# A change to a kernel

A Trainium2 kernel in Tile for eight cores. Each change is traced through the code before it is run; then its result is given, and at the end why.

## The inputs

From the reference program:

~~~python
D_MODEL = 1024
BATCH = 1
SEQ = 1024
DEPTH = 1
N_META = 16
SSM_WIDTH = 1024
SSM_GROUP = 16
SSM_GROUPS = SSM_WIDTH // SSM_GROUP
SSM_STATE = 64
DT_MIN = 1e-3
DT_MAX = 1e-1
HGRN_WIDTH = 1024
HGRN_HEAD_DIM = 128
HGRN_HEADS = HGRN_WIDTH // HGRN_HEAD_DIM
HGRN_CHUNK = 16
D_FF = 2816
CONV_WIDTH = 3
EPS = 1e-6
IN_COLS = SSM_WIDTH + 4 * HGRN_WIDTH + 2 * D_MODEL
kernel_name = 'hybrid_s5_hgrn2_gated_merge_block'
_drawn_inputs = setup_float32
def setup_float32(seed: int = 0) -> dict:
    key = jax.random.key(0)
    ks = jax.random.split(key, 24)
    f32 = jnp.float32
    def nrm(k, shape, scale):
        return jax.random.normal(k, shape, f32) * scale
    n_idx = jnp.arange(SSM_STATE, dtype=f32)
    return {
        'x': nrm(ks[0], (BATCH, SEQ, D_MODEL), 1.0),
        'meta_tokens': nrm(ks[1], (N_META, D_MODEL), 1.0),
        'mix_norm_g': 1.0 + nrm(ks[2], (DEPTH, D_MODEL), 0.02),
        'w_in': nrm(ks[3], (DEPTH, D_MODEL, IN_COLS), D_MODEL ** -0.5),
        'ssm_lambda_re': -0.5 + nrm(ks[4], (DEPTH, SSM_GROUPS, SSM_STATE), 0.01),
        'ssm_lambda_im': math.pi * n_idx + nrm(ks[5], (DEPTH, SSM_GROUPS, SSM_STATE), 0.01),
        'ssm_log_dt': jax.random.uniform(ks[6], (DEPTH, SSM_GROUPS), f32, math.log(DT_MIN), math.log(DT_MAX)),
        'ssm_b_re': nrm(ks[7], (DEPTH, SSM_GROUPS, SSM_STATE, SSM_GROUP), (2 * SSM_GROUP) ** -0.5),
        'ssm_b_im': nrm(ks[8], (DEPTH, SSM_GROUPS, SSM_STATE, SSM_GROUP), (2 * SSM_GROUP) ** -0.5),
        'ssm_c_re': nrm(ks[9], (DEPTH, SSM_GROUPS, SSM_GROUP, SSM_STATE), SSM_STATE ** -0.5),
        'ssm_c_im': nrm(ks[10], (DEPTH, SSM_GROUPS, SSM_GROUP, SSM_STATE), SSM_STATE ** -0.5),
        'ssm_d': nrm(ks[11], (DEPTH, SSM_WIDTH), 1.0),
        'ssm_w_glu': nrm(ks[12], (DEPTH, SSM_WIDTH, SSM_WIDTH), SSM_WIDTH ** -0.5),
        'w_ssm_proj': nrm(ks[13], (DEPTH, SSM_WIDTH, D_MODEL), SSM_WIDTH ** -0.5),
        'hgrn_lb_logits': nrm(ks[14], (DEPTH + 1, HGRN_WIDTH), 0.1),
        'hgrn_norm_g': 1.0 + nrm(ks[15], (DEPTH, HGRN_HEAD_DIM), 0.02),
        'w_hgrn_proj': nrm(ks[16], (DEPTH, HGRN_WIDTH, D_MODEL), HGRN_WIDTH ** -0.5),
        'w_out': nrm(ks[17], (DEPTH, D_MODEL, D_MODEL), D_MODEL ** -0.5),
        'ffn_norm_g': 1.0 + nrm(ks[18], (DEPTH, D_MODEL), 0.02),
        'w_up': nrm(ks[19], (DEPTH, D_MODEL, 2 * D_FF), D_MODEL ** -0.5),
        'conv_w': nrm(ks[20], (DEPTH, CONV_WIDTH, 2 * D_FF), CONV_WIDTH ** -0.5),
        'conv_b': nrm(ks[21], (DEPTH, 2 * D_FF), 0.01),
        'w_down': nrm(ks[22], (DEPTH, D_FF, D_MODEL), D_FF ** -0.5),
        'final_norm_g': 1.0 + nrm(ks[23], (D_MODEL,), 0.02),
    }
def setup_float32(seed=0):
    import zlib
    import numpy as np
    out = dict(_drawn_inputs(seed))
    spreads = {}
    factors = {'mix_norm_g': 3.572,
     'ssm_lambda_re': 64.0,
     'ssm_lambda_im': 25.256,
     'ssm_log_dt': 25.84,
     'ssm_b_re': 36.152,
     'ssm_b_im': 35.768,
     'ssm_c_re': 35.968,
     'ssm_c_im': 35.872,
     'hgrn_norm_g': 8.0,
     'ffn_norm_g': 12.265,
     'conv_b': 23.195,
     'final_norm_g': 8.447}
    for name, (base, spread) in spreads.items():
        noise = np.random.default_rng([zlib.crc32(name.encode()), seed]).standard_normal(out[name].shape)
        drawn = base * np.exp(spread * noise) if base else spread * noise
        out[name] = __import__('jax').numpy.asarray(drawn.astype(out[name].dtype))
    for name, factor in factors.items():
        out[name] = (out[name] * factor).astype(out[name].dtype)
    return out
def setup_inputs():
    return {k: jnp.asarray(v).astype(jnp.bfloat16) for k, v in setup_float32(0).items()}
~~~

## The kernel

This version passes the check below.

~~~python
import math
import ml_dtypes
import numpy as np
import concourse.bass as bass
from concourse import mybir
from concourse.kernels.custom_comms import mesh
AF = mybir.ActivationFunctionType
ALU = mybir.AluOpType
F32 = mybir.dt.float32
BF = mybir.dt.bfloat16
MULT, ADD, SUB = ALU.mult, ALU.add, ALU.subtract
CORES = ("core_a", "core_b", "hbm")
NT = 1040
EPS = 1e-6
MAGIC = 12582912.0
TWO_PI = 2.0 * math.pi
GROUPS = [list(range(8))]
CH = [(0, 272), (272, 656), (656, 1040)]
TRIPLES = [(0, 3), (3, 6), (6, 8)]
def input_shard_spec():
    return {
        "ssm_lambda_re": (None, CORES, None),
        "ssm_lambda_im": (None, CORES, None),
        "ssm_log_dt": (None, CORES),
        "ssm_b_re": (None, CORES, None, None),
        "ssm_b_im": (None, CORES, None, None),
        "ssm_c_re": (None, CORES, None, None),
        "ssm_c_im": (None, CORES, None, None),
        "ssm_d": (None, CORES),
        "hgrn_lb_logits": (None, CORES),
    }
def _constants():
    f = np.zeros((128, 144), np.float32)
    f[:, 0:9] = np.arange(9)
    f[:64, 9:13] = [0.25, 0.5, 0.25, 0.5]
    f[64:, 9:13] = [0.0, 0.25, 0.5, 0.75]
    f[:, 13:143] = np.arange(130)
    b = np.zeros((128, 416), np.float32)
    i = np.arange(128)
    b[i, i] = 1.0
    b[i, 128 + (7 - i // 16) * 16 + i % 16] = 1.0
    s, t = np.meshgrid(i, i, indexing="ij")
    b[:, 256:384] = (s // 32 == t // 32) & (s <= t)
    b[i, 384 + i % 32] = 1.0
    return f, b.astype(ml_dtypes.bfloat16)
def kernel(tc, ins, outs):
    nc = tc.nc
    V, A, G, T, S = nc.vector, nc.scalar, nc.gpsimd, nc.tensor, nc.sync
    out = outs[0]
    pid = S.partition_id()
    pidv = V.partition_id()
    cf_np, cb_np = _constants()
    cf_d = nc.inline_tensor(cf_np, name="cst_f")
    cb_d = nc.inline_tensor(cb_np, name="cst_b")
    loads = []
    def wload(dst, src):
        d = S.dma_start(out=dst, in_=src)
        if len(loads) >= 2:
            tc.add_manual_dep(
                d.ins,
                loads[-2].ins.name,
                mybir.DependencyInfo(mybir.DependencyClass.Sync, mybir.DependencyReason.DATA),
                reason="limit loads in flight",
            )
        loads.append(d)
        return d
    keep = tc.alloc_tile_pool(name="keep", bufs=1)
    psum = tc.alloc_tile_pool(name="psum", bufs=3, space=bass.MemoryType.PSUM)
    psumf = tc.alloc_tile_pool(name="psumf", bufs=3, space=bass.MemoryType.PSUM)
    psumg = tc.alloc_tile_pool(name="psumg", bufs=2, space=bass.MemoryType.PSUM)
    arena = tc.alloc_tile_pool(name="arena", bufs=1)
    W_, X_, A_ = 0, 65536, 113152
    offs_ = {}
    def region(base, items):
        for name, size in items:
            offs_[name] = base
            base += (size + 31) // 32 * 32
        return base
    region(W_, [("wglu", 16384), ("wsp", 16384), ("whp", 16384), ("wout", 16384)])
    region(W_, [("dn1", 8192), ("dn2", 8192), ("dn3", 8192), ("dn4", 8192), ("dn5", 8192), ("dn0", 8192)])
    region(
        W_ + 49152,
        [("sm", 640), ("bt", 2048), ("P", 1152), ("r4", 1152), ("w4", 1152), ("CC", 1024), ("B01", 1024)]
        + [("xa", 4096), ("xb", 4096)],
    )
    offs_["Tm"], offs_["XT"], offs_["U"] = offs_["bt"], offs_["xa"], offs_["xb"]
    region(
        W_ + 49152,
        [("hid", 5632), ("cv0", 1024), ("cv1", 1024), ("cv2", 1024), ("sl0", 512), ("sl1", 512), ("sl2", 512)]
        + [("ss", 32)],
    )
    region(X_, [("xT", 16640), ("xg", 16640)] + [(f"wA{i}", 2048) for i in range(7)])
    region(X_, [("up0", 8192), ("up1", 8192)])
    region(offs_["wA5"], [("ya", 2080), ("sgm0", 800), ("sgm1", 800)])
    region(offs_["xg"], [("up2", 8192), ("up3", 8192)])
    region(X_, [("every", 16384)])
    e_ = region(offs_["wA0"], [("sendA", 6240)])
    region(e_, [("gB", 2048), ("ot", 2048), ("junk0", 1024), ("junk1", 1024)])
    e_ = region(
        A_,
        [("sq1", 6272), ("sinT", 2080), ("cosT", 2080), ("M12", 4608), ("BZ", 3840), ("X", 2048)]
        + [("Wc", 2080), ("Ws", 2080), ("sel", 4096)],
    )
    region(offs_["sq1"], [("va0", 1568), ("vb0", 1568), ("va1", 1568), ("vb1", 1568)])
    offs_["smask"] = offs_["Wc"]
    end_a = region(
        e_,
        [("rstd", 4160), ("fsg", 4160), ("kvx", 4032), ("lf", 4352), ("cum", 4160), ("cc", 4160), ("qz", 2080), ("kraw", 2080)]
        + [("vt", 2304), ("kk_", 2304), ("ma", 4608), ("mb", 4608), ("sq0", 6144), ("uT", 2112), ("dg", 768)]
        + [("mk", 288), ("u9", 288), ("bR", 256), ("bI", 256), ("crow", 512), ("vrow", 256), ("lr", 32), ("li", 32)]
        + [("ld", 32), ("dsk", 256), ("dt8", 32), ("tau8", 64), ("cwr", 512), ("em", 160), ("rho", 128)]
        + [("rst", 64), ("msb", 64)],
    )
    for alias, name in (
        [("u130", "lf"), ("rt", "cum"), ("rt2", "cc"), ("oT", "ma"), ("ors", "mb"), ("sendB", "qz"), ("Yg", "kraw")]
    ):
        offs_[alias] = offs_[name]
    region(offs_["sq0"], [("kt", 2080), ("qt", 2080)])
    offs_["kvs"] = offs_["fsg"]
    region(offs_["fsg"], [("eq", 2080), ("ek", 2080)])
    region(offs_["lf"], [("sc", 2304), ("sp0", 1024), ("sp1", 1024)])
    offs_["sgs"], offs_["ogz"] = offs_["cum"], offs_["qz"]
    region(offs_["cc"], [("ogs", 2080), ("osq", 2080)])
    region(offs_["uT"], [("gz0", 1024), ("gz1", 1024)])
    end_b = region(
        A_,
        [(f"up{j}", 8192) for j in (4, 5, 6)]
        + [("m1", 4608)]
        + [(f"up{j}", 8192) for j in (7, 8, 9, 10)]
        + [("mg", 2080), ("h2", 4160), ("h2b", 2048), ("hsq", 2080), ("z2", 2080)]
        + [("m20", 1568), ("m21", 1568), ("r2", 544)],
    )
    class _Arena:
        def __init__(self):
            self.turn = {}
        def tile(self, shape, dtype, name, tag=None, bufs=1):
            key = name
            if bufs > 1:
                n = self.turn.get(name, 0)
                self.turn[name] = n + 1
                key = f"{name}{n % bufs}"
            return arena.tile(shape, dtype, name=f"t_{key}", tag=f"{key}_{len(self.turn)}_{self.uid()}", offset=offs_[key])
        def uid(self):
            self.turn["_"] = self.turn.get("_", 0) + 1
            return self.turn["_"]
    pa = wb = fin = pb = _Arena()
    def ps(dtype=F32):
        if dtype == F32:
            return psum.tile([128, 512], F32, tag="ps", name="ps")
        return psum.tile([128, 1024], BF, tag="ps", name="psb")
    phase = [0, [], []]
    def act(ph, o, i, func, **kw):
        assert ph >= phase[0]
        if ph > phase[0]:
            phase[:] = [ph, [], phase[1]]
        ins_ = A.preload_act_table_set(func) if isinstance(func, str) else A.activation(o, i, func, **kw)
        for before in phase[2]:
            tc.add_manual_dep(
                ins_.ins,
                before,
                mybir.DependencyInfo(mybir.DependencyClass.NoSync, mybir.DependencyReason.DATA),
                reason="function table order",
            )
        if isinstance(func, str):
            phase[2] = phase[2] + [ins_.ins.name]
        phase[1].append(ins_.ins.name)
        return ins_
    def pg():
        return psumg.tile([128, 512], F32, tag="pg", name="pg")
    def pf(dtype=F32):
        if dtype == F32:
            return psumf.tile([128, 512], F32, tag="pf", name="pf")
        return psumf.tile([128, 1024], BF, tag="pf", name="pfb")
    cf = keep.tile([128, 144], F32, name="cf")
    cb = keep.tile([128, 416], BF, name="cb")
    lr = pa.tile([128, 8], BF, name="lr")
    li = pa.tile([128, 8], BF, name="li")
    ld = pa.tile([128, 8], BF, name="ld")
    dsk = pa.tile([128, 128], BF, name="dsk")
    bR = pa.tile([128, 8, 16], BF, name="bR")
    bI = pa.tile([128, 8, 16], BF, name="bI")
    crow = pa.tile([128, 2, 2, 64], BF, name="crow")
    vrow = pa.tile([19, 128], BF, name="vrow")
    xT = pa.tile([128, 8, NT], BF, name="xT")
    wA = [pa.tile([128, 8, 128], BF, name=f"wA{i}") for i in range(7)]
    wv = ins["w_in"][0].rearrange("(k p) (i c) -> p k i c", p=128, i=7)
    def load_wa(i):
        S.dma_start(out=wA[i][:], in_=wv[:, :, i, bass.ds(pid * 128, 128)])
    def load_x(lo, hi):
        S.dma_start_transpose(xT[:, :, lo:hi], ins["x"][0, lo - 16 : hi - 16, :])
    S.dma_start_transpose(xT[:, :, 0:16], ins["meta_tokens"][:, :])
    G.dma_start(out=ld[:], in_=ins["ssm_log_dt"][:, :].to_broadcast([128, 8]))
    for t_, n_ in ((li, "ssm_lambda_im"), (lr, "ssm_lambda_re")):
        for h in range(2):
            G.dma_start(out=t_[64 * h : 64 * h + 64, :], in_=ins[n_][0].rearrange("g n -> n g"))
    G.dma_start(out=vrow[0:8, :], in_=ins["mix_norm_g"].rearrange("o (k p) -> (o k) p", p=128))
    A.dma_start(out=cb[:], in_=cb_d[:, :])
    A.dma_start(out=cf[:], in_=cf_d[:, :])
    for h in range(2):
        A.dma_start(out=bR[64 * h : 64 * h + 64, :, :], in_=ins["ssm_b_re"][0].rearrange("g n h -> n g h"))
        A.dma_start(out=bI[64 * h : 64 * h + 64, :, :], in_=ins["ssm_b_im"][0].rearrange("g n h -> n g h"))
    for r, n_ in ((0, "ssm_c_re"), (1, "ssm_c_im")):
        G.dma_start(
            out=crow[:, r],
            in_=ins[n_][0].rearrange("g h n -> (g h) n").unsqueeze(1).to_broadcast([128, 2, 64]),
        )
    G.dma_start(out=dsk[:], in_=ins["ssm_d"][:, :].to_broadcast([128, 128]))
    G.dma_start(out=vrow[8:16, :], in_=ins["ffn_norm_g"].rearrange("o (k p) -> (o k) p", p=128))
    G.dma_start(out=vrow[16:17, :], in_=ins["hgrn_norm_g"][:, :])
    G.dma_start(out=vrow[17:19, :], in_=ins["hgrn_lb_logits"][:, :])
    load_x(16, 272)
    load_wa(2)
    load_x(272, 656)
    load_wa(1)
    load_x(656, 1040)
    for i in (0, 3, 5, 6, 4):
        load_wa(i)
    cwr = pa.tile([128, 2, 128], BF, name="cwr")
    S.dma_start(out=cwr[0:88, 0, :], in_=ins["conv_w"][0, 0:2, :].rearrange("j (m p) -> (j m) p", p=128))
    S.dma_start(out=cwr[0:44, 1, :], in_=ins["conv_w"][0, 2, :].rearrange("(m p) -> m p", p=128))
    S.dma_start(out=cwr[44:88, 1, :], in_=ins["conv_b"][0].rearrange("(m p) -> m p", p=128))
    ident, anti, bmask, esel = cb[:, 0:128], cb[:, 128:256], cb[:, 256:384], cb[:, 384:416]
    wglu = wb.tile([128, 8, 1024], BF, name="wglu")
    wsp = wb.tile([128, 8, 1024], BF, name="wsp")
    whp = wb.tile([128, 8, 1024], BF, name="whp")
    for t_, n_ in ((wglu, "ssm_w_glu"), (wsp, "w_ssm_proj"), (whp, "w_hgrn_proj")):
        v_ = ins[n_][0].rearrange("(k p) c -> p k c", p=128)
        for h in range(2):
            wload(t_[:, 4 * h : 4 * h + 4, :], v_[:, 4 * h : 4 * h + 4, :])
    up_t = {}
    upv = ins["w_up"][0].rearrange("(k p) (u c) -> p k u c", p=128, u=2)
    def load_up(pool, j):
        t_ = pool.tile([128, 8, 2, 256], BF, name=f"up{j}")
        for u in range(2):
            wload(t_[:, :, u, :], upv[:, :, u, 256 * j : 256 * j + 256])
        up_t[j] = t_
    ones = keep.tile([128, 128], BF, name="ones")
    V.memset(ones[:], 1.0 / 1024)
    ones_v = keep.tile([128, 128], BF, name="ones_v")
    V.memset(ones_v[:], 1.0 / 128)
    halfpi = keep.tile([128, 1], F32, name="halfpi")
    V.memset(halfpi[:], 1.570796)
    epsb = keep.tile([128, 1], F32, name="epsb")
    V.memset(epsb[:], EPS)
    onesq = keep.tile([128, 128], BF, name="onesq")
    V.memset(onesq[:], 1.0)
    mhalf = keep.tile([128, 1], F32, name="mhalf")
    G.memset(mhalf[:], -0.5)
    pv = ps(BF)
    T.transpose(pv[:, 0:8], vrow[0:8, :], ident[0:8, 0:8])
    vecs = keep.tile([128, 8], F32, name="vecs")
    V.tensor_copy(vecs[:], pv[:, 0:8])
    sm = pa.tile([128, 20, 8], F32, name="sm")
    def q_(i):
        return sm[:, i, :]
    dt8 = pa.tile([128, 8], F32, name="dt8")
    act(0, None, None, "natural_log_exp_and_others")
    act(0, dt8[:], ld[:], AF.Exp)
    V.tensor_mul(q_(0), lr[:], dt8[:])
    u9 = pa.tile([128, 8, 9], F32, name="u9")
    kio, offs, cio = cf[:, 0:9], cf[:, 9:13], cf[:, 13:143]
    kb = kio.unsqueeze(1).to_broadcast([128, 8, 9])
    mk = pa.tile([128, 8, 9], F32, name="mk")
    V.tensor_tensor(mk[:], q_(0).unsqueeze(2).to_broadcast([128, 8, 9]), kb, MULT)
    act(0, mk[:], mk[:], AF.Exp)
    V.tensor_mul(q_(1), li[:], dt8[:])
    V.tensor_scalar(q_(2), q_(1), 1.0 / TWO_PI, MAGIC, MULT, ADD)
    V.tensor_scalar(q_(2), q_(2), MAGIC, None, SUB)
    V.scalar_tensor_tensor(q_(3), q_(2), -6.28125, q_(1), MULT, ADD)
    V.scalar_tensor_tensor(q_(3), q_(2), -0.0019350051879882812, q_(3), MULT, ADD)
    V.scalar_tensor_tensor(q_(3), q_(2), -3.0199159819e-7, q_(3), MULT, ADD)
    V.tensor_scalar(q_(3), q_(3), 3.1415925, -3.1415925, ALU.min, ALU.max)
    act(1, None, None, "silu_and_others")
    act(1, q_(6), q_(0), AF.Tanh, scale=0.5)
    act(1, q_(4), q_(3), AF.Sin)
    act(1, q_(5), q_(3), AF.Sin, scale=0.5)
    V.tensor_scalar(q_(7), q_(6), -1.0, 1.0, MULT, ADD)
    V.reciprocal(q_(7), q_(7))
    V.scalar_tensor_tensor(q_(8), q_(6), 2.0, q_(7), MULT, MULT)
    V.scalar_tensor_tensor(q_(9), q_(5), -2.0, q_(5), MULT, MULT)
    V.scalar_tensor_tensor(q_(10), q_(9), 1.0, q_(8), ADD, MULT)
    V.tensor_add(q_(10), q_(10), q_(9))
    V.scalar_tensor_tensor(q_(11), q_(8), 1.0, q_(4), ADD, MULT)
    V.tensor_mul(q_(12), lr[:], lr[:])
    V.tensor_mul(q_(13), li[:], li[:])
    V.tensor_add(q_(12), q_(12), q_(13))
    V.reciprocal(q_(12), q_(12))
    V.tensor_mul(q_(14), q_(10), lr[:])
    V.tensor_mul(q_(15), q_(11), li[:])
    V.tensor_add(q_(14), q_(14), q_(15))
    V.tensor_mul(q_(14), q_(14), q_(12))
    V.tensor_mul(q_(16), q_(11), lr[:])
    V.tensor_mul(q_(17), q_(10), li[:])
    V.tensor_sub(q_(16), q_(16), q_(17))
    V.tensor_mul(q_(16), q_(16), q_(12))
    V.tensor_scalar(q_(18), q_(3), 1.0 / TWO_PI, None, MULT)
    xg = pa.tile([128, 8, NT], BF, name="xg")
    rstd = pa.tile([128, NT], F32, name="rstd")
    rst = pa.tile([128, 9], F32, name="rst")
    msb = pa.tile([128, 9], F32, name="msb")
    uT = pa.tile([128, NT], BF, name="uT")
    qz = pa.tile([128, NT], BF, name="qz")
    fsg = pa.tile([128, NT], F32, name="fsg")
    def mm_proj(i, lo, hi, bank=None):
        p_ = (bank or pg)()
        for k in range(8):
            T.matmul(p_[:, 0 : hi - lo], lhsT=wA[i][:, k, :], rhs=xg[:, k, lo:hi], start=k == 0, stop=k == 7)
        return p_[:, 0 : hi - lo]
    def blk(b):
        return (16 + 128 * b, 128) if b < 8 else (0, 16)
    BLOCKS = [(8, 0, 1), (2, 3, 4), (5, 6, 7)]
    def x_gain(ci):
        lo, hi = CH[ci]
        for k in range(8):
            V.tensor_scalar(xg[:, k, lo:hi], xT[:, k, lo:hi], vecs[:, k : k + 1], None, MULT)
    def x_norm(ci):
        lo, hi = CH[ci]
        n = hi - lo
        sq = pa.tile([128, 8, 384], BF, name=f"sq{ci % 2}")
        A.activation(sq[:, 0:5, 0:n], xT[:, 0:5, lo:hi], AF.Square)
        V.tensor_mul(sq[:, 5:8, 0:n], xT[:, 5:8, lo:hi], xT[:, 5:8, lo:hi])
        p_ = ps()
        for b in BLOCKS[ci]:
            c0, m = blk(b)
            for k in range(8):
                T.matmul(
                    p_[0:m, b : b + 1], lhsT=sq[:, k, c0 - lo : c0 - lo + m], rhs=ones[:, 0:1], start=k == 0, stop=k == 7
                )
        dg = pa.tile([128, 3, 128], BF, name="dg")
        p2 = ps()
        pieces = [(0, 2, 128), (8, 9, 16)] if ci == 0 else [(BLOCKS[ci][0], BLOCKS[ci][2] + 1, 128)]
        for b0, b1, m in pieces:
            V.tensor_scalar(msb[0:m, b0:b1], p_[0:m, b0:b1], EPS, None, ADD)
            G.tensor_tensor(rst[0:m, b0:b1], msb[0:m, b0:b1], mhalf[0:m].to_broadcast([m, b1 - b0]), ALU.pow)
        for j, b in enumerate(BLOCKS[ci]):
            c0, m = blk(b)
            V.tensor_scalar(dg[0:m, j, 0:m], ident[0:m, 0:m], rst[0:m, b : b + 1], None, MULT)
            T.matmul(p2[:, c0 - lo : c0 - lo + m], lhsT=onesq[0:m, :], rhs=dg[0:m, j, 0:m], start=True, stop=True)
        A.activation(rstd[:, lo:hi], p2[:, 0:n], AF.Copy)
    x_gain(0)
    x_norm(0)
    pend = [(i, mm_proj(i, *CH[0])) for i in (2, 1)]
    def evac_fq(ci):
        lo, hi = CH[ci]
        V.tensor_mul(fsg[:, lo:hi], pend[0][1], rstd[:, lo:hi])
        V.tensor_mul(qz[:, lo:hi], pend[1][1], rstd[:, lo:hi])
    evac_fq(0)
    def x_chunk(ci):
        x_gain(ci)
        x_norm(ci)
        pend[:] = [(i, mm_proj(i, *CH[ci])) for i in (2, 1)]
        evac_fq(ci)
    V.tensor_tensor(u9[:], q_(18).unsqueeze(2).to_broadcast([128, 8, 9]), kb, MULT)
    w4 = pa.tile([128, 4, 72], F32, name="w4")
    r4 = pa.tile([128, 4, 72], F32, name="r4")
    V.tensor_tensor(
        w4[:],
        u9[:].rearrange("p g k -> p (g k)").unsqueeze(1).to_broadcast([128, 4, 72]),
        offs.unsqueeze(2).to_broadcast([128, 4, 72]),
        ADD,
    )
    V.tensor_scalar(r4[:], w4[:], MAGIC, None, ADD)
    V.scalar_tensor_tensor(w4[:], r4[:], MAGIC, w4[:], SUB, SUB)
    act(1, r4[:], w4[:], AF.Sin, scale=-6.283184)
    x_chunk(1)
    P = pa.tile([128, 4, 8, 9], F32, name="P")
    V.tensor_tensor(
        P[:].rearrange("p v g k -> p v (g k)"),
        r4[:],
        mk[:].rearrange("p g k -> p (g k)").unsqueeze(1).to_broadcast([128, 4, 72]),
        MULT,
    )
    tau8 = pa.tile([128, 2, 8], F32, name="tau8")
    V.tensor_scalar(tau8[:, 0, :], q_(18), 8.0, MAGIC, MULT, ADD)
    V.tensor_scalar(tau8[:, 0, :], tau8[:, 0, :], MAGIC, None, SUB)
    V.scalar_tensor_tensor(tau8[:, 1, :], q_(18), 8.0, tau8[:, 0, :], MULT, SUB)
    u130 = pa.tile([128, 8, 130], F32, name="u130", tag="big0")
    G.tensor_tensor(
        u130[:],
        tau8[:, 1, :].unsqueeze(2).to_broadcast([128, 8, 130]),
        cio.unsqueeze(1).to_broadcast([128, 8, 130]),
        MULT,
    )
    rt = pa.tile([128, 8, 130], F32, name="rt", tag="big1")
    rt2 = pa.tile([128, 8, 130], F32, name="rt2", tag="big2")
    sinT = pa.tile([128, 8, 130], BF, name="sinT")
    cosT = pa.tile([128, 8, 130], BF, name="cosT")
    V.tensor_scalar(rt[:], u130[:], MAGIC, None, ADD)
    V.scalar_tensor_tensor(rt[:], rt[:], MAGIC, u130[:], SUB, SUB)
    act(1, sinT[:], rt[:], AF.Sin, scale=-6.283184)
    A.activation(rt2[:], rt[:], AF.Abs)
    act(1, cosT[:], rt2[:], AF.Sin, scale=-6.283184, bias=halfpi[:])
    x_chunk(2)
    for lo, hi in CH:
        V.tensor_mul(uT[:, lo:hi], mm_proj(0, lo, hi, pf), rstd[:, lo:hi])
    xown = keep.tile([128, 8, 130], BF, name="xown")
    V.tensor_copy(xown[:], xT[:, :, bass.ds(pidv * 128 + 14, 130)])
    for j in range(2):
        load_up(pa, j)
    pc = ps(BF)
    for r in range(2):
        T.transpose(pc[:, 128 * r : 128 * r + 128], crow[:, r].rearrange("p d n -> p (d n)"), ident)
    CC = pa.tile([128, 2, 8, 16], F32, name="CC")
    A.activation(CC[:].rearrange("p r g h -> p (r g h)"), pc[:, 0:256], AF.Copy)
    M12 = pa.tile([128, 2, 8, 9, 16], BF, name="M12")
    def m_mats(m, va, vb, op):
        ma = pa.tile([128, 8, 9, 16], F32, name="ma", tag="mtmp2")
        mb = pa.tile([128, 8, 9, 16], F32, name="mb", tag="mtmp3")
        for t_, vi, r in ((ma, va, 0), (mb, vb, 1)):
            G.tensor_tensor(
                t_[:],
                P[:, vi].unsqueeze(3).to_broadcast([128, 8, 9, 16]),
                CC[:, r].unsqueeze(2).to_broadcast([128, 8, 9, 16]),
                MULT,
            )
        return G.tensor_tensor(M12[:, m], ma[:], mb[:], op)
    m_mats(0, 2, 3, ADD)
    bt = pa.tile([128, 4, 128], F32, name="bt")
    B01 = pa.tile([128, 2, 8, 16], F32, name="B01")
    def b3(i):
        return bt[:, i, :].rearrange("p (g h) -> p g h", h=16)
    crb = q_(14).unsqueeze(2).to_broadcast([128, 8, 16])
    cib = q_(16).unsqueeze(2).to_broadcast([128, 8, 16])
    V.tensor_tensor(b3(0), bR[:], crb, MULT)
    V.tensor_tensor(b3(1), bI[:], cib, MULT)
    V.tensor_sub(B01[:, 0], b3(0), b3(1))
    V.tensor_tensor(b3(2), bI[:], crb, MULT)
    V.tensor_tensor(b3(3), bR[:], cib, MULT)
    V.tensor_add(B01[:, 1], b3(2), b3(3))
    sel = pa.tile([128, 2, 8, 128], BF, name="sel")
    G.memset(sel[:], 0.0)
    G.tensor_copy(
        sel[:].rearrange("p b j (jj h) -> p b (j jj) h", h=16)[:, :, ::9, :],
        esel.rearrange("p (b h) -> p b h", b=2).unsqueeze(2).to_broadcast([128, 2, 8, 16]),
    )
    BZ = pa.tile([128, 8, 15, 16], BF, name="BZ")
    G.memset(BZ[:], 0.0)
    smask = pa.tile([128, NT], BF, name="smask")
    G.memset(smask[:], 1.0)
    G.memset(smask[:, 0:1], 0.0)
    G.memset(smask[:, 16:NT].rearrange("p (c t) -> p c t", t=32)[:, :, 0:1], 0.0)
    X = pa.tile([128, 8, 8, 16], BF, name="X")
    xa = pa.tile([128, 8, 8, 16], F32, name="xa", tag="mtmp0")
    xb = pa.tile([128, 8, 8, 16], F32, name="xb", tag="mtmp1")
    for t_, vi in ((xa, 0), (xb, 1)):
        V.tensor_tensor(
            t_[:, :, 0:8, :],
            P[:, vi, :, 0:8].unsqueeze(3).to_broadcast([128, 8, 8, 16]),
            B01[:, vi].unsqueeze(2).to_broadcast([128, 8, 8, 16]),
            MULT,
        )
    V.tensor_add(X[:], xa[:, :, 0:8, :], xb[:, :, 0:8, :])
    tc.hold_ready_signals(GROUPS, behind=m_mats(1, 3, 2, SUB).ins)
    pv2 = ps(BF)
    T.transpose(pv2[:, 0:19], vrow[:, :], ident[0:19, 0:19])
    vec2 = keep.tile([128, 19], F32, name="vec2")
    V.tensor_copy(vec2[:], pv2[:, 0:19])
    lbd = keep.tile([128, 4], F32, name="lbd")
    V.tensor_sub(lbd[:, 0:1], vec2[:, 17:18], vec2[:, 18:19])
    ghalf = vec2[:, 16:17]
    pcw = ps(BF)
    for h in range(2):
        T.transpose(pcw[:, 88 * h : 88 * h + 88], cwr[0:88, h, :], ident[0:88, 0:88])
    cw = keep.tile([128, 4, 44], F32, name="cw")
    V.tensor_copy(cw[:].rearrange("p a b -> p (a b)"), pcw[:, 0:176])
    act(1, lbd[:, 1:2], lbd[:, 0:1], AF.Tanh, scale=0.5)
    V.tensor_scalar(lbd[:, 2:3], lbd[:, 1:2], -0.25, 0.25, MULT, ADD)
    V.tensor_scalar(lbd[:, 3:4], lbd[:, 1:2], 0.25, 0.75, MULT, ADD)
    act(1, fsg[:], fsg[:], AF.Tanh, scale=0.5)
    lf = pa.tile([128, NT], F32, name="lf")
    act(2, None, None, "natural_log_exp_and_others")
    act(2, lf[:], fsg[:], AF.Ln, scale=lbd[:, 2:3], bias=lbd[:, 3:4])
    cum = pa.tile([128, NT], F32, name="cum")
    V.tensor_tensor_scan(cum[:], smask[:], lf[:], 0.0, MULT, ADD)
    kraw = pa.tile([128, NT], BF, name="kraw")
    V.tensor_scalar(kraw[:], fsg[:], -1.0, 1.0, MULT, ADD)
    cumx = cum[:, 16:NT].rearrange("p (c t) -> p c t", t=32)
    cc = pa.tile([128, NT], F32, name="cc", tag="big5")
    V.tensor_scalar(cc[:, 0:16], cum[:, 0:16], cum[:, 7:8], None, SUB)
    V.tensor_tensor(
        cc[:, 16:NT].rearrange("p (c t) -> p c t", t=32), cumx, cumx[:, :, 15:16].to_broadcast([128, 32, 32]), SUB
    )
    em = pa.tile([128, 33], F32, name="em")
    rho = pa.tile([128, 32], F32, name="rho")
    V.tensor_sub(em[:, 0:1], cum[:, 15:16], cum[:, 7:8])
    V.tensor_sub(em[:, 1:33].unsqueeze(2), cumx[:, :, 31:32], cumx[:, :, 15:16])
    V.tensor_add(rho[:].unsqueeze(2), cumx[:, :, 15:16], em[:, 0:32].unsqueeze(2))
    act(2, rho[:], rho[:], AF.Exp)
    eq = pa.tile([128, NT], BF, name="eq", tag="big1")
    ek = pa.tile([128, NT], BF, name="ek", tag="big2")
    act(2, ek[:], cc[:], AF.Exp, scale=-1.0)
    act(2, eq[:], cc[:], AF.Exp)
    kt = pa.tile([128, NT], BF, name="kt")
    qt = pa.tile([128, NT], BF, name="qt")
    V.scalar_tensor_tensor(kt[:], kraw[:], lbd[:, 2:3], ek[:], MULT, MULT)
    V.tensor_mul(qt[:], qz[:], eq[:])
    pk = ps(BF)
    for b in range(8):
        T.transpose(pk[:, 128 * b : 128 * b + 128], kt[:, 16 + 128 * b : 144 + 128 * b], ident)
    pk2 = ps(BF)
    T.transpose(pk2[0:16, 0:128], kt[:, 0:16], ident)
    kk_ = pa.tile([128, 9, 128], BF, name="kk_")
    A.activation(kk_[:, 0:8, :].rearrange("p b d -> p (b d)"), pk[:], AF.Copy)
    A.activation(kk_[0:16, 8, :], pk2[0:16, 0:128], AF.Copy)
    vt = pa.tile([128, 9, 128], BF, name="vt")
    for b0 in range(0, 9, 4):
        p_ = pg()
        b1 = min(b0 + 4, 9)
        for b in range(b0, b1):
            c0, m = blk(b)
            for k in range(8):
                T.matmul(
                    p_[0:m, 128 * (b - b0) : 128 * (b - b0) + 128],
                    lhsT=xg[:, k, c0 : c0 + m],
                    rhs=wA[3][:, k, :],
                    start=k == 0,
                    stop=k == 7,
                )
        for b in range(b0, b1):
            m = blk(b)[1]
            A.activation(
                vt[0:m, b, :], p_[0:m, 128 * (b - b0) : 128 * (b - b0) + 128], AF.Copy, scale=rst[0:m, b : b + 1]
            )
    sc = pa.tile([128, 9, 128], BF, name="sc")
    for hf in range(2):
        p_ = ps()
        for b in range(4 * hf, 4 * hf + 4):
            sl = slice(16 + 128 * b, 144 + 128 * b)
            T.matmul(p_[:, 128 * (b % 4) : 128 * (b % 4) + 128], lhsT=kt[:, sl], rhs=qt[:, sl], start=True, stop=True)
        V.tensor_tensor(
            sc[:, 4 * hf : 4 * hf + 4, :],
            p_[:].rearrange("p (b t) -> p b t", b=4),
            bmask.unsqueeze(1).to_broadcast([128, 4, 128]),
            MULT,
        )
    p_ = ps()
    T.matmul(p_[0:16, 0:16], lhsT=kt[:, 0:16], rhs=qt[:, 0:16], start=True, stop=True)
    V.tensor_tensor(sc[0:16, 8, 0:16], p_[0:16, 0:16], bmask[0:16, 0:16], MULT)
    oT = pa.tile([128, NT], F32, name="oT", tag="big0")
    pO = ps()
    T.matmul(pO[:, 0:16], lhsT=vt[0:16, 8, :], rhs=sc[0:16, 8, 0:16], start=True, stop=True)
    A.activation(oT[:, 0:16], pO[:, 0:16], AF.Copy)
    pK = ps()
    T.matmul(pK[:, 0:128], lhsT=kk_[0:16, 8, :], rhs=vt[0:16, 8, :], start=True, stop=True)
    sgs = pa.tile([128, 8, 128], F32, name="sgs")
    A.activation(sgs[:, 0, :], pK[:, 0:128], AF.Copy)
    kvs = pa.tile([128, 32, 128], BF, name="kvs")
    kv4 = kvs[:].rearrange("p (b a) d -> p a b d", a=4)
    for hf in range(2):
        for a in range(4):
            kv = ps()
            for bb in range(4):
                b = 4 * hf + bb
                T.matmul(
                    kv[:, 128 * bb : 128 * bb + 128],
                    lhsT=kk_[32 * a : 32 * a + 32, b, :],
                    rhs=vt[32 * a : 32 * a + 32, b, :],
                    start=True,
                    stop=True,
                )
            A.activation(kv4[:, a, 4 * hf : 4 * hf + 4, :], kv[:].rearrange("p (b d) -> p b d", b=4), AF.Copy)
    for b in range(8):
        if b % 4 == 0:
            pO = ps()
        o = 128 * (b % 4)
        T.matmul(pO[:, o : o + 128], lhsT=vt[:, b, :], rhs=sc[:, b, :], start=b % 4 == 0, stop=False, skip_group_check=True)
        for a in range(4):
            c = 4 * b + a
            if c == 31:
                break
            nx = sgs[:, (c + 1) % 8, :]
            V.scalar_tensor_tensor(nx, sgs[:, c % 8, :], rho[:, c : c + 1], kvs[:, c, :], MULT, ADD)
        sp = pa.tile([128, 4, 128], BF, name="sp", bufs=2)
        G.tensor_tensor(
            sp[:],
            sgs[:, 4 * (b % 2) : 4 * (b % 2) + 4, :],
            rho[:, 4 * b : 4 * b + 4].unsqueeze(2).to_broadcast([128, 4, 128]),
            MULT,
        )
        for a in range(4):
            T.matmul(
                pO[:, o + 32 * a : o + 32 * a + 32],
                lhsT=sp[:, a, :],
                rhs=qt[:, 16 + 128 * b + 32 * a : 48 + 128 * b + 32 * a],
                start=False,
                stop=b % 4 == 3 and a == 3,
                skip_group_check=True,
            )
        if b % 4 == 3:
            h0 = 16 + 512 * (b // 4)
            A.activation(oT[:, h0 : h0 + 512], pO[:], AF.Copy)
    px = pf(BF)
    for g in range(8):
        T.transpose(px[:, 128 * g : 128 * g + 128], X[:, g].rearrange("p k h -> p (k h)"), ident)
    XT = pa.tile([128, 2, 8, 2, 64], BF, name="XT")
    px4 = px[:].rearrange("p (g r n) -> p g r n", g=8, r=2)
    A.activation(XT[:, 0], px4, AF.Copy)
    V.tensor_copy(XT[:, 1, :, 0, :], px4[:, :, 1, :])
    V.tensor_scalar(XT[:, 1, :, 1, :], px4[:, :, 0, :], -1.0, None, MULT)
    Tm = pa.tile([128, 8, 128], BF, name="Tm")
    G.tensor_tensor(
        Tm[:].rearrange("p g (j h) -> p g j h", h=16),
        anti.rearrange("p (j h) -> p j h", h=16).unsqueeze(1).to_broadcast([128, 8, 8, 16]),
        dsk[:].rearrange("p (g h) -> p g h", h=16).unsqueeze(2).to_broadcast([128, 8, 8, 16]),
        MULT,
    )
    for hf in range(2):
        p_ = pf()
        for gg in range(4):
            g = 4 * hf + gg
            for kk in range(7, -1, -1):
                j = 7 - kk
                T.matmul(
                    p_[:, 128 * gg + 16 * j : 128 * gg + 128],
                    lhsT=BZ[:, g, 7 - kk : 15 - kk, :].rearrange("p k h -> p (k h)"),
                    rhs=M12[:, 0, g, 0 : kk + 1, :].rearrange("p k h -> p (k h)"),
                    start=kk == 7,
                    stop=kk == 0,
                    skip_group_check=True,
                )
        Th = Tm[:, 4 * hf : 4 * hf + 4, :].rearrange("p g c -> p (g c)")
        V.tensor_add(Th, Th, p_[:])
    U = pa.tile([128, 8, 130], BF, name="U")
    for a in range(4):
        p_ = pf()
        for b in range(2):
            for kk in range(8):
                T.matmul(
                    p_[:, 130 * b : 130 * b + 130],
                    lhsT=sel[32 * a : 32 * a + 32, b, kk, :],
                    rhs=uT[32 * a : 32 * a + 32, :].rearrange("p (c j) -> p c j", j=8)[:, :, 7 - kk],
                    start=kk == 0,
                    stop=kk == 7,
                )
        A.activation(U[:, 2 * a : 2 * a + 2, :].rearrange("p b c -> p (b c)"), p_[:, 0:260], AF.Copy)
    Wc = pa.tile([128, 8, 130], BF, name="Wc")
    Ws = pa.tile([128, 8, 130], BF, name="Ws")
    G.memset(Wc[:, :, 0:1], 0.0)
    G.memset(Ws[:, :, 0:1], 0.0)
    Yg = pa.tile([128, 8, 130], BF, name="Yg")
    for g0, g1 in TRIPLES:
        n = (g1 - g0) * 130
        pV, pW = pf(), pf()
        for g in range(g0, g1):
            o = 130 * (g - g0)
            T.matmul(pV[:, o : o + 130], lhsT=XT[:, 0, g].rearrange("p r n -> p (r n)"), rhs=U[:, g, :], start=True, stop=True)
            T.matmul(pW[:, o : o + 130], lhsT=XT[:, 1, g].rearrange("p r n -> p (r n)"), rhs=U[:, g, :], start=True, stop=True)
        va = pa.tile([128, 390], F32, name="va", tag="va", bufs=2)
        vb = pa.tile([128, 390], F32, name="vb", tag="vb", bufs=2)
        V.tensor_mul(va[:, 0:n], pV[:, 0:n], cosT[:, g0:g1, :].rearrange("p g c -> p (g c)"))
        V.tensor_mul(vb[:, 0:n], pW[:, 0:n], sinT[:, g0:g1, :].rearrange("p g c -> p (g c)"))
        V.tensor_add(va[:, 0:n], va[:, 0:n], vb[:, 0:n])
        for g in range(g0, g1):
            o = 130 * (g - g0)
            V.tensor_tensor_scan(
                vb[:, o : o + 130], mk[:, g, 8:9].to_broadcast([128, 130]), va[:, o : o + 130], 0.0, MULT, ADD
            )
        vb3 = vb[:, 0:n].rearrange("p (g c) -> p g c", c=130)[:, :, 0:129]
        G.tensor_tensor(Wc[:, g0:g1, 1:130], vb3, cosT[:, g0:g1, 0:129], MULT)
        G.tensor_tensor(Ws[:, g0:g1, 1:130], vb3, sinT[:, g0:g1, 0:129], MULT)
    sendA = pa.tile([128, 8, 3, 130], BF, name="sendA")
    sendB = pa.tile([128, 8, 130], BF, name="sendB")
    for g0, g1 in TRIPLES:
        n = (g1 - g0) * 130
        pY = pf()
        for g in range(g0, g1):
            o = 130 * (g - g0)
            T.matmul(pY[:, o : o + 130], lhsT=Tm[:, g, :], rhs=U[:, g, :], start=True, stop=False)
            T.matmul(pY[:, o : o + 130], lhsT=M12[:, 0, g, 1:9, :].rearrange("p k h -> p (k h)"), rhs=Wc[:, g, :], start=False, stop=False)
            T.matmul(pY[:, o : o + 130], lhsT=M12[:, 1, g, 1:9, :].rearrange("p k h -> p (k h)"), rhs=Ws[:, g, :], start=False, stop=True)
        act(3, Yg[:, g0:g1, :].rearrange("p g c -> p (g c)"), pY[:, 0:n], AF.Gelu_apprx_tanh)
    ysend = sendA[:, :, 0, 2:130].rearrange("p s (t i) -> p i s t", i=8)
    for a in range(4):
        p_ = pf()
        for b in range(2):
            for g in range(8):
                T.matmul(
                    p_[:, 130 * b : 130 * b + 130],
                    lhsT=sel[32 * a : 32 * a + 32, b, g, :],
                    rhs=Yg[32 * a : 32 * a + 32, g, :],
                    start=g == 0,
                    stop=g == 7,
                )
        pb3 = p_[:, 0:260].rearrange("p (b c) -> p b c", b=2)
        for b in range(2):
            V.tensor_copy(ysend[:, 2 * a + b], pb3[:, b, 2:130].rearrange("p (s t) -> p s t", t=16))
        if a == 3:
            V.tensor_copy(sendA[:, :, 0, 0:2].rearrange("p s b -> p b s"), pb3[:, :, 1:129:16])
    wout = wb.tile([128, 8, 1024], BF, name="wout")
    v_ = ins["w_out"][0].rearrange("(k p) c -> p k c", p=128)
    for h in range(2):
        wload(wout[:, 4 * h : 4 * h + 4, :], v_[:, 4 * h : 4 * h + 4, :])
    for j in (4, 5, 6):
        load_up(pa, j)
    GCH = [(0, 16), (16, 528), (528, 1040)]
    def to_blocks(dst, lo, hi, write):
        if lo == 0:
            write(dst[:, 0:1, 0:2], 14, 16, 1)
            return
        b0 = (lo - 16) // 128
        write(dst[:, b0 : b0 + 4, 2:130], 0, 512, 4)
        nb = min(4, 7 - b0)
        write(dst[:, b0 + 1 : b0 + 1 + nb, 0:2], 126, 128, nb)
    def cols(t_, c0, c1, nb):
        if nb == 1:
            return t_[:, c0:c1].unsqueeze(1)
        if c1 - c0 == 512:
            return t_.rearrange("p (b t) -> p b t", t=128)
        return t_.rearrange("p (b t) -> p b t", t=128)[:, 0:nb, c0:c1]
    for i, slot in ((5, 1), (6, 2)):
        for lo, hi in GCH:
            p_ = mm_proj(i, lo, hi)
            gz = pa.tile([128, 512], BF, name="gz", bufs=2)
            V.tensor_mul(gz[:, 0 : hi - lo], p_, rstd[:, lo:hi])
            to_blocks(
                sendA[:, :, slot, :],
                lo,
                hi,
                lambda o, c0, c1, nb: act(4, o, cols(gz, c0, c1, nb), AF.Sigmoid),
            )
    recvA = keep.tile([128, 8, 3, 130], BF, name="recvA")
    recvB = keep.tile([128, 8, 130], BF, name="recvB")
    mesh.tile_mesh_alltoall_device(
        tc,
        recvA[:].rearrange("p s v t -> p s (v t)"),
        sendA[:].rearrange("p s v t -> p s (v t)"),
        replica_groups=GROUPS,
    )
    ogs = pa.tile([128, NT], BF, name="ogs")
    ogz = pa.tile([128, NT], BF, name="ogz")
    for lo, hi in GCH:
        V.tensor_mul(ogz[:, lo:hi], mm_proj(4, lo, hi), rstd[:, lo:hi])
        act(4, ogs[:, lo:hi], ogz[:, lo:hi], AF.Sigmoid)
        G.tensor_tensor(ogs[:, lo:hi], ogs[:, lo:hi], ogz[:, lo:hi], MULT)
    for j in range(2, 4):
        load_up(pa, j)
    ya = pb.tile([128, 8, 130], BF, name="ya")
    def tok_mm(w, rhs, evac):
        for ti, (c0, c1) in enumerate(TRIPLES):
            p_ = (pg, pf)[ti % 2]()
            for c in range(c0, c1):
                o = 130 * (c - c0)
                for k in range(8):
                    T.matmul(p_[:, o : o + 130], lhsT=w[:, k, 128 * c : 128 * c + 128], rhs=rhs(k), start=k == 0, stop=k == 7)
            evac(p_[:, 0 : 130 * (c1 - c0)].rearrange("p (c t) -> p c t", t=130), c0, c1)
    def evac_glu(p_, c0, c1):
        sgm = pb.tile([128, 3, 130], BF, name="sgm", tag="sgm", bufs=2)
        act(4, sgm[:, 0 : c1 - c0, :], p_, AF.Sigmoid)
        V.tensor_mul(ya[:, c0:c1, :], sgm[:, 0 : c1 - c0, :], recvA[:, c0:c1, 0, :])
    tok_mm(wglu, lambda k: recvA[:, k, 0, :], evac_glu)
    act(5, None, None, "natural_log_exp_and_others")
    osq = pa.tile([128, NT], BF, name="osq")
    ors = pa.tile([128, NT], F32, name="ors")
    for lo, hi in GCH:
        n = hi - lo
        A.activation(osq[:, lo:hi], oT[:, lo:hi], AF.Square)
        p_ = ps()
        T.matmul(p_[:, 0:n], lhsT=ones_v[:], rhs=osq[:, lo:hi], start=True, stop=True)
        act(5, ors[:, lo:hi], p_[:, 0:n], AF.Ln, bias=epsb[:])
        act(5, ors[:, lo:hi], ors[:, lo:hi], AF.Exp, scale=-0.5)
        V.scalar_tensor_tensor(ors[:, lo:hi], oT[:, lo:hi], ghalf, ors[:, lo:hi], MULT, MULT)
        o_, g_ = ors[:, lo:hi], ogs[:, lo:hi]
        to_blocks(
            sendB[:],
            lo,
            hi,
            lambda o, c0, c1, nb: V.tensor_mul(o, cols(o_, c0, c1, nb), cols(g_, c0, c1, nb)),
        )
    mesh.tile_mesh_alltoall_device(tc, recvB[:], sendB[:], replica_groups=GROUPS)
    for j in range(7, 11):
        load_up(pa, j)
    m1 = pb.tile([128, 8, 130], F32, name="m1")
    mg = pb.tile([128, 8, 130], BF, name="mg")
    tok_mm(wsp, lambda k: ya[:, k, :], lambda p_, c0, c1: V.tensor_mul(m1[:, c0:c1, :], p_, recvA[:, c0:c1, 1, :]))
    def evac_h(p_, c0, c1):
        m2 = pb.tile([128, 3, 130], F32, name="m2", tag="m2", bufs=2)
        V.tensor_mul(m2[:, 0 : c1 - c0, :], p_, recvA[:, c0:c1, 2, :])
        G.tensor_tensor(mg[:, c0:c1, :], m2[:, 0 : c1 - c0, :], m1[:, c0:c1, :], ADD)
    tok_mm(whp, lambda k: recvB[:, k, :], evac_h)
    h2 = pb.tile([128, 8, 130], F32, name="h2")
    h2b = pb.tile([128, 8, 128], BF, name="h2b")
    hsq = pb.tile([128, 8, 130], BF, name="hsq")
    def evac_o(p_, c0, c1):
        V.tensor_add(h2[:, c0:c1, :], p_, xown[:, c0:c1, :])
        A.activation(hsq[:, c0:c1, :], h2[:, c0:c1, :], AF.Square)
        G.tensor_copy(h2b[:, c0:c1, :], h2[:, c0:c1, 2:130])
    tok_mm(wout, lambda k: mg[:, k, :], evac_o)
    p_ = ps()
    for k in range(8):
        T.matmul(p_[:, 0:130], lhsT=ones[:], rhs=hsq[:, k, :], start=k == 0, stop=k == 7)
    r2 = pb.tile([128, 130], F32, name="r2")
    act(5, r2[:], p_[:, 0:130], AF.Ln, bias=epsb[:])
    act(5, r2[:], r2[:], AF.Exp, scale=-0.5)
    z2 = pb.tile([128, 8, 130], BF, name="z2")
    for k in range(8):
        V.scalar_tensor_tensor(z2[:, k, :], h2[:, k, :], vec2[:, 8 + k : 9 + k], r2[:], MULT, MULT)
    gB = fin.tile([128, 1024], BF, name="gB")
    wload(gB[:], ins["final_norm_g"][:].unsqueeze(0).to_broadcast([128, 1024]))
    dn_t = []
    dnv = ins["w_down"][0].rearrange("(f p) c -> p f c", p=128)
    for j in range(6):
        f0, f1 = 4 * j, min(4 * j + 4, 22)
        t_ = pa.tile([128, 4, 1024], BF, name=f"dn{j}")
        wload(t_[:, 0 : f1 - f0, :], dnv[:, f0:f1, :])
        dn_t.append(t_)
    hid = fin.tile([128, 22, 128], BF, name="hid")
    for ft in [2 * j + h for j in (0, 1, 4, 5, 6, 2, 3, 7, 8, 9, 10) for h in range(2)]:
        w_ = up_t[ft // 2]
        co = 128 * (ft % 2)
        p_ = (pf, ps, pg)[ft % 3]()
        for u in range(2):
            for k in range(8):
                T.matmul(p_[:, 130 * u : 130 * u + 130], lhsT=w_[:, k, u, co : co + 128], rhs=z2[:, k, :], start=k == 0, stop=k == 7)
        cv = fin.tile([128, 2, 128], F32, name="cv", tag="cv", bufs=3)
        for u in range(2):
            m = ft + 22 * u
            b_ = 130 * u
            A.activation(cv[:, u, :], p_[:, b_ + 2 : b_ + 130], AF.Identity, scale=cw[:, 2, m : m + 1], bias=cw[:, 3, m : m + 1])
            V.scalar_tensor_tensor(cv[:, u, :], p_[:, b_ + 1 : b_ + 129], cw[:, 1, m : m + 1], cv[:, u, :], MULT, ADD)
            V.scalar_tensor_tensor(cv[:, u, :], p_[:, b_ : b_ + 128], cw[:, 0, m : m + 1], cv[:, u, :], MULT, ADD)
        sl = fin.tile([128, 128], F32, name="sl", tag="sl", bufs=3)
        act(6, sl[:], cv[:, 0, :], AF.Silu)
        G.tensor_tensor(hid[:, ft, :], sl[:], cv[:, 1, :], MULT)
    pd = [ps(), ps()]
    for n in range(2):
        for k in range(8):
            if k // 4 == n:
                T.matmul(pd[n][:, 128 * (k % 4) : 128 * (k % 4) + 128], lhsT=h2b[:, k, :], rhs=ident, start=k % 4 == 0, stop=False, skip_group_check=True)
    for ft in range(22):
        for n in range(2):
            T.matmul(pd[n][:], lhsT=hid[:, ft, :], rhs=dn_t[ft // 4][:, ft % 4, 512 * n : 512 * n + 512], start=False, stop=ft == 21, skip_group_check=True)
    ss = fin.tile([128, 4], F32, name="ss")
    for n in range(2):
        junk = fin.tile([128, 512], BF, name="junk", tag="junk", bufs=2)
        A.activation(junk[:], pd[n][:], AF.Square, accum_out=ss[:, n : n + 1])
    V.tensor_add(ss[:, 2:3], ss[:, 0:1], ss[:, 1:2])
    V.tensor_scalar(ss[:, 2:3], ss[:, 2:3], 1.0 / 1024, EPS, MULT, ADD)
    G.tensor_tensor(ss[:, 3:4], ss[:, 2:3], mhalf[:], ALU.pow)
    ot = fin.tile([128, 1024], BF, name="ot")
    for n in range(2):
        V.scalar_tensor_tensor(ot[:, 512 * n : 512 * n + 512], pd[n][:], ss[:, 3:4], gB[:, 512 * n : 512 * n + 512], MULT, MULT)
    every = fin.tile([128, 8, 1024], BF, name="every")
    mesh.tile_mesh_allgather_device(tc, every[:], ot[:], "R p f -> S p R f", replica_groups=GROUPS)
    S.dma_start(out=out[0].rearrange("(r p) f -> p r f", r=8), in_=every[:])
    arena.release()
    psumg.release()
    psumf.release()
    psum.release()
    keep.release()
~~~

## The check

Each version is built for the chip and then run in the instruction-level simulator with its race detector on. The run must end, and the outputs must be finite and agree with the reference within bounds. A version can fail by a data race, a semaphore race, a deadlock, NaN or inf, wrong values, a read of memory that it has not written, or a refusal by the build. The simulator fills memory that was never written with NaN and refuses most reads of bytes that still belong to an earlier tile. Tile gives a tile its slot at its first write; tiles of one tag take their slots in the order in which the code first writes them, while other ready work may be reordered; a deadlock over slots is found when the kernel is built. The race detector takes semaphore waits and drains, with what follows from them, as order. Queue order serves between TensorE's matmuls and transposes, except in the row-tile case below; on another engine it does not order a compute instruction's write after an earlier compute instruction's read, whatever the distance. It also counts as data races, when nothing orders them, two engines on one PSUM bank and 32-partition quadrant, reads included; two matmuls from different row tiles of one tiling mode into one bank and quadrant; and two Pool instructions in which different Q7 cores both read or both write the same 16 partitions, the cores being counted from each operand's start partition. A wait on an engine's compute instruction covers its earlier compute instructions. Most reads of SBUF or PSUM bytes last written under another tensor's name are refused, padding included.

## Change 1, to the kernel above

~~~diff
--- before.py
+++ after.py
@@ -4,6 +4,9 @@
 import concourse.bass as bass
 from concourse import mybir
 from concourse.kernels.custom_comms import mesh
+from concourse.kernels.custom_comms.operand import get_peer_info
+from concourse.libnrt import PhysicalAddress
+from concourse.replica_groups import logical_to_physical_core_id
 AF = mybir.ActivationFunctionType
 ALU = mybir.AluOpType
 F32 = mybir.dt.float32
@@ -840,8 +843,32 @@
     for n in range(2):
         V.scalar_tensor_tensor(ot[:, 512 * n : 512 * n + 512], pd[n][:], ss[:, 3:4], gB[:, 512 * n : 512 * n + 512], MULT, MULT)
     every = fin.tile([128, 8, 1024], BF, name="every")
-    mesh.tile_mesh_allgather_device(tc, every[:], ot[:], "R p f -> S p R f", replica_groups=GROUPS)
-    S.dma_start(out=out[0].rearrange("(r p) f -> p r f", r=8), in_=every[:])
+    def first_core(arm):
+        phys = logical_to_physical_core_id(arm.logical - arm.logical % 8, arm.node_id_4)
+        return PhysicalAddress.from_phys(phys % 128, node_id=arm.pa.node_id)
+    with tc.collective(replica_groups=GROUPS, shared_outs=[every[:]], sems=1) as cc:
+        for arm in tc.SwitchCoreId([mybir.EngineType.Pool], n=128):
+            rank, dst = arm.logical % 8, first_core(arm)
+            if rank:
+                peer = get_peer_info(arm.pa, dst)
+                cc.remote_dma(
+                    every[:, rank, :],
+                    ot[:],
+                    remote_sem=cc.sems[0],
+                    pid=peer.peer_pid,
+                    routing_id=peer.peer_routing_id,
+                    dma_engine_mask=peer.peer_dma_mask,
+                )
+            else:
+                cc.wait_entry_barrier(synchronizes=[])
+                total = 0
+                for other in range(1, 8):
+                    phys = logical_to_physical_core_id(arm.logical + other, arm.node_id_4)
+                    src = PhysicalAddress.from_phys(phys % 128, node_id=arm.pa.node_id)
+                    total += get_peer_info(src, dst).peer_dma_mask.bit_count()
+                cc.wait_inc(cc.sems[0], total, acquire=[every[:, 1:8, :]])
+    S.dma_start(out=out[0, 0:128, :], in_=ot[:])
+    S.dma_start(out=out[0, 128:1024, :].rearrange("(r p) f -> p r f", r=7), in_=every[:, 1:8, :])
     arena.release()
     psumg.release()
     psumf.release()
~~~

### Trace

1. The diff, hunk by hunk.
 - Imports: `get_peer_info`, `PhysicalAddress` and `logical_to_physical_core_id` are added. No buffer is touched.
 - Tail: `mesh.tile_mesh_allgather_device(tc, every[:], ot[:], ...)` and the single `S.dma_start(out=out[0]..., in_=every[:])` are removed.
 - Added: `first_core`, a `tc.collective` with `shared_outs=[every[:]]` and one semaphore, and a `SwitchCoreId` over Pool with `n=128`. Each arm either sends `ot` into `every[:, rank, :]` on the first core or waits on `cc.sems[0]`.
 - Added: two loads into `out`, rows 0:128 from `ot[:]` and rows 128:1024 from `every[:, 1:8, :]`.

2. Shapes and addresses. `ot` is [128, 1024] in bf16, 2048 bytes per partition. `every` is [128, 8, 1024] in bf16, 16384 bytes per partition. `region(X_, [("every", 16384)])` puts it at 65536 to 81920. Slot r lies at 65536 + 2048·r, so slots 1 to 7 cover 67584 to 81920. `out[0, 128:1024, :]` has 896 rows, and `r=7` gives p = 128, which matches the [128, 7, 1024] source. `out[0, 0:128, :]` matches `ot[:]`. No shape disagrees and no new space is taken.

3. Who else uses those bytes: `region(X_, [("xT", 16640), ("xg", 16640)] ...)` places `xT` over 65536 to 82176, and `region(X_, [("up0", 8192), ("up1", 8192)])` places `up0` at 65536 to 73728 and `up1` at 73728 to 81920. `for j in range(2): load_up(pa, j)` fills both on every core. Thus before the tail, the last local writer of slots 1 to 3 is `up0` and of slots 4 to 7 is `up1`. The boundary at 73728 is exactly the start of slot 4. Under the name `every` no byte has been written yet on any core.

4. Is the send legal for its memory? `ot` is SBUF and `every[:, rank, :]` is SBUF on another core; PSUM is not involved. Two `V.scalar_tensor_tensor` instructions write the halves of `ot` before the collective, and `ot` is an ordinary tile, so the remote read and the local `S.dma_start(... in_=ot[:])` both depend on those writes. Both only read `ot`, so their mutual order does not matter. This closes.

5. The arms by hand.
 - logical 0: `rank` = 0, so the else branch runs. It waits for entry with `synchronizes=[]`, then waits for `total`. It writes nothing into `every`.
 - logical 1: `rank` = 1, `dst` = `first_core(arm)`, where `arm.logical - arm.logical % 8` = 0. The write goes to slot 1 of core 0.
 - logical 4: the write goes to slot 4 of core 0, bytes 73728 to 75776 there.
 - logical 7: the write goes to slot 7 of core 0, bytes 79872 to 81920 there.
 For an arm such as logical 13, `rank` = 5 and the base is 8, so the pattern repeats within its group of eight.

6. Does core 0's count agree? The loop runs `other` from 1 to 7 and adds the number of bits of the same `peer_dma_mask` that each sender passes as `dma_engine_mask`. Sender and receiver call `get_peer_info` with the same source and destination: `arm.pa` on the sender, and `PhysicalAddress.from_phys` of `arm.logical + other` on the receiver. If each engine in the mask raises `cc.sems[0]` once, the wait reaches exactly `total` only after all seven have landed. The Trainium skill's page on DMA says that a semaphore counts participating engines and that only the full count means all data landed, so waiting for the whole sum is the safe form. The internals of `remote_dma` are not printed. On the printed lines core 0 does not hang and does not run early, and `acquire=[every[:, 1:8, :]]` ties the later load to the wait.

7. Could a sender overwrite `up0` or `up1` on core 0 while its matmuls still read them? The collective names `every` in `shared_outs` and has an entry barrier through which the receiver's readiness is given. The lines that make `remote_dma` wait for it are not printed. The new tile overlaps `up0` and `up1`, whose readers are the up-projection matmuls, and `ot` itself on core 0 comes after those through `hid` and `pd`. No certain race is shown.

8. What do cores 1 to 7 hold in `every`? The removed gather, "R p f -> S p R f", delivered all eight slots to every core. In the new code the only write into `every` is `cc.remote_dma(every[:, rank, :], ot[:], ...)`, and its destination is always `first_core(arm)`. Core 3, for example, sends slot 3 to core 0 and receives nothing: no arm has core 3 as `dst`. Its arm also has no `cc.wait_inc`. So on cores 1 to 7 slots 1 to 7 of `every` receive no bytes at all under that name.

9. Do those cores skip the read? The two final lines stand outside the `for arm` loop and outside any condition:
 `S.dma_start(out=out[0, 128:1024, :].rearrange("(r p) f -> p r f", r=7), in_=every[:, 1:8, :])`.
 Every core executes it. On core 3 it reads bytes 67584 to 81920 of each partition, last written by the loads of `up0` and `up1`. The check refuses most reads of bytes last written under another tensor's name. Declaring `every` in `shared_outs` makes the build expect remote writes, but no instruction on the printed lines performs them on these cores. Nothing closes this suspicion, and it is met on any schedule.

10. The values, were the read to go through: on core 3 rows 0:128 of `out` would hold core 3's own `ot`, which belongs to rows 384:512, and rows 128:1024 would hold pieces of `w_up`. Those are finite but wrong. On core 0 rank 0's `ot` is rows 0:128 and slots 1 to 7 are rows 128:1024 in order, so core 0's output is correct. Whether the other cores' outputs are compared is not printed, yet the refused read comes before any comparison.

11. Weighing. Shapes, addresses and the count on core 0 agree. The certain fault is the unconditional load of `every[:, 1:8, :]` on seven cores that nobody writes to, over bytes that still belong to `up0` and `up1`. Wrong values on those cores would follow only if the read were allowed. The forecast is a refused read of another tile's data; the remaining doubt lies in how the collective's declared output is recorded on cores that receive nothing.

Verdict before the run: it reads memory that it has not written, or goes out of bounds (chance of passing: 14 in 100).

### Result

The version read memory that it had not written, or went out of bounds.

~~~text
concourse.bass_interp.WorkerFailure: Worker process crashed during simulation: 2 (exit code 1)
Worker 2 raised RuntimeError: Attempt to read data for sbuf tensor t_every_2348 (id: 211) accessed memory that's potentially conflicting with
- t_up0_495 (line 145, id: 62)
- t_up1_498 (line 145, id: 63)
~~~

## Why change 1 failed

Another version passed the same check. Against the failing version:

~~~diff
--- before.py
+++ after.py
@@ -807,6 +807,7 @@
         wload(t_[:, 0 : f1 - f0, :], dnv[:, f0:f1, :])
         dn_t.append(t_)
     hid = fin.tile([128, 22, 128], BF, name="hid")
+    every = None
     for ft in [2 * j + h for j in (0, 1, 4, 5, 6, 2, 3, 7, 8, 9, 10) for h in range(2)]:
         w_ = up_t[ft // 2]
         co = 128 * (ft % 2)
@@ -824,6 +825,10 @@
         sl = fin.tile([128, 128], F32, name="sl", tag="sl", bufs=3)
         act(6, sl[:], cv[:, 0, :], AF.Silu)
         G.tensor_tensor(hid[:, ft, :], sl[:], cv[:, 1, :], MULT)
+        if ft == 14:
+            every = fin.tile([128, 8, 1024], BF, name="every")
+        if 14 <= ft < 18:
+            G.memset(every[:, 2 * (ft - 14) : 2 * (ft - 14) + 2, :], 0.0)
     pd = [ps(), ps()]
     for n in range(2):
         for k in range(8):
@@ -842,7 +847,6 @@
     ot = fin.tile([128, 1024], BF, name="ot")
     for n in range(2):
         V.scalar_tensor_tensor(ot[:, 512 * n : 512 * n + 512], pd[n][:], ss[:, 3:4], gB[:, 512 * n : 512 * n + 512], MULT, MULT)
-    every = fin.tile([128, 8, 1024], BF, name="every")
     def first_core(arm):
         phys = logical_to_physical_core_id(arm.logical - arm.logical % 8, arm.node_id_4)
         return PhysicalAddress.from_phys(phys % 128, node_id=arm.pa.node_id)
~~~

Every core runs `S.dma_start(out=out[0, 128:1024, :]..., in_=every[:, 1:8, :])`, but the only writes into `every` are the `cc.remote_dma(every[:, rank, :], ot[:], ...)` calls, whose `dst` is always `first_core(arm)`. Cores other than the first receive nothing. Their load does not hang either: after the switch it waits for the largest total that any arm announced, and the join pads the arms that announced less up to it. Their slots 1 to 7, bytes 67584 to 81920, were last written as `up0` (65536 to 73728) and `up1` (73728 to 81920), and worker 2's message names exactly these two tensors. The deciding rule is in the check: most reads of bytes last written under another tensor's name are refused, and this load is one of them. The removed `tile_mesh_allgather_device` had filled all eight slots on every core.

Hunks 1 and 2 give `every` a local first write on every core, inside the loop: at `ft` 14 to 17 `G.memset` zeroes two slots each, all eight in total. By then `up0` and `up1` have been consumed, since j = 0 and 1 lead the loop order. Hunk 3 drops the late allocation.

The memset gives the other cores defined bytes, but not the gathered rows: they still store their own `ot` and then zeros. So it removes the stale read without restoring the gather there. That this passed suggests that only the first core's output is compared, which is likely and not printed. On a chip the unrepaired load would copy leftover weights into `out` on seven cores; the first core's result would be right if its sends are held as step 7 supposes.

The trace in hindsight. The forecast was right. Steps 8 and 9 decided it: no arm has any other core as `dst`, and the load stands outside the switch. The recount agrees: slot r at 65536 + 2048·r, slots 1 to 3 in `up0` and 4 to 7 in `up1`, 896 rows as 7 times 128. Step 5 is wrong in one point: the arm of logical 0 does not itself wait for `total`. `cc.wait_inc` by default executes nothing and only declares the coming count; what waits is the later load, because `acquire=` names its bytes. The forecast does not rest on that point. Steps 6 and 7 rested on the unprinted inside of `remote_dma`; the repaired version kept the count and the sends and passed, so step 6 hid no fault that the check reports. That pass does not settle step 7, since the memsets now stand between the readers of `up0` and `up1` and the sends. Step 10 left open whether other cores' outputs are compared; the pass with zeros there makes it likely that they are not. Step 11's doubt about a declared output on cores that receive nothing is settled: `shared_outs` did not count as a write.

To carry over. When an all-to-all gather is replaced by sends to one core, check for each core which instruction writes the destination before any load that every core still runs. Declaring a buffer as shared output did not count as writing it here.
